# A change to a kernel

A Trainium2 kernel in Tile. Each change is traced through the code before it is run; then its result is given, and at the end why.

## The inputs

From the reference program:

~~~python
D_MODEL = 1024
BATCH = 1
SEQ = 512
DEPTH = 2
N_MIXERS = 2
EPS = 1e-6
HYENA_ORDER = 2
HYENA_EMB_DIM = 33
HYENA_BANDS = (HYENA_EMB_DIM - 1) // 2
HYENA_FILTER_HIDDEN = 64
HYENA_SHORT_CONV = 3
HYENA_FAST_DECAY_PCT = 0.3
HYENA_SLOW_DECAY_PCT = 1.5
HYENA_DECAY_TARGET = 1e-2
HYENA_N_DIRS = 2
MLA_HEADS = 8
QK_NOPE = 128
QK_ROPE = 64
V_HEAD = 128
Q_LORA = 256
KV_LORA = 128
ROPE_THETA = 10000.0
Q_BLOCK = 128
SOFTMAX_SCALE = 1.0 / math.sqrt(QK_NOPE + QK_ROPE)
N_EXPERTS = 16
EXPERT_FF = 1024
EC_CAPACITY_FACTOR = 2
kernel_name = 'hybrid_hyena_mla_ecmoe_encoder'
~~~

The reference program's inputs, by name, type and shape:

~~~text
x: float32 [1, 512, 1024]
c: float32 [1, 1024]
positions: int32 [1, 512]
ada_w: float32 [2, 1024, 6144]
ada_b: float32 [2, 6144]
norm_mix_g: float32 [2, 1024]
norm_ffn_g: float32 [2, 1024]
hy_w_in: float32 [1, 1024, 3072]
hy_b_in: float32 [1, 3072]
hy_conv_w: float32 [1, 3, 3072]
hy_conv_b: float32 [1, 3072]
hy_f_w1: float32 [1, 33, 64]
hy_f_b1: float32 [1, 64]
hy_f_w2: float32 [1, 64, 64]
hy_f_b2: float32 [1, 64]
hy_f_w3: float32 [1, 64, 2048]
hy_f_freq: float32 [1, 64]
hy_f_bias: float32 [1, 1, 1024]
hy_w_out: float32 [1, 1024, 1024]
hy_b_out: float32 [1, 1024]
mla_w_in: float32 [1, 1024, 448]
mla_q_norm_g: float32 [1, 256]
mla_w_qb: float32 [1, 256, 1536]
mla_kv_norm_g: float32 [1, 128]
mla_w_kvb: float32 [1, 128, 2048]
mla_w_out: float32 [1, 1024, 1024]
moe_w_router: float32 [2, 1024, 16]
moe_w_gate: float32 [2, 16, 1024, 1024]
moe_w_up: float32 [2, 16, 1024, 1024]
moe_w_down: float32 [2, 16, 1024, 1024]
final_norm_g: float32 [1024]
~~~

## The kernel

This version passes the check below. Parts that the changes do not touch are left out, as marked.

~~~python
import math
from contextlib import ExitStack
import concourse.bass as bass
import concourse.tile as tile
# ... lines 5 to 10 stand in the diff
AF = mybir.ActivationFunctionType
OP = mybir.AluOpType
AX = mybir.AxisListType
P = 128
D = 1024
T = 512
NC = T // P
KD = D // P
HL = 512
EPS = 1e-6
NE = 16
CAP = 64
FF = 1024
HEADS = 8
SM_SCALE = 1.0 / math.sqrt(192.0)
TWO_PI = 2.0 * math.pi
MAGIC = 12582912.0
PI_A = 6.28125
PI_B = 0.0019340515136718750
PI_C = TWO_PI - PI_A - PI_B
def build(tc, ins, out, dbg=None):
    nc = tc.nc
    ctx = ExitStack()
    with ctx:
        _build(ctx, tc, nc, ins, out, dbg)
# ... lines 36 to 50 stand in the diff
        return psp.tile([P, HL], FT, name=name, tag="bk")
    def tap(name, ap):
        if dbg and name in dbg:
            nc.sync.dma_start(dbg[name], ap)
    def dram(name):
# ... lines 56 to 61 stand in the diff
    wf = sm.tile([P, 2, 64], FT, name="wf")
    V.memset(wf, 0.0)
    load(wf[0:33, 0, :], dram("hy_f_w1")[0])
    load(wf[0:64, 1, :], dram("hy_f_w2")[0])
    fb = sm.tile([64, 3], FT, name="fb")
    with nc.allow_non_contiguous_dma(reason="small columns"):
        for i, n in enumerate(("hy_f_b1", "hy_f_b2", "hy_f_freq")):
            load(fb[:, i:i + 1], dram(n)[0].rearrange("(p o) -> p o", o=1))
    v2 = t2("v2", [P, P])
    load(v2[0:8], dram("c")[0].rearrange("(a p) -> a p", p=P))
    load(v2[8:24], dram("norm_mix_g").rearrange("l (a p) -> (l a) p", p=P))
    load(v2[24:40], dram("norm_ffn_g").rearrange("l (a p) -> (l a) p", p=P))
    load(v2[40:42], dram("mla_q_norm_g")[0].rearrange("(a p) -> a p", p=P))
    load(v2[42:43], dram("mla_kv_norm_g")[0].rearrange("(a p) -> a p", p=P))
    v3 = t2("v3", [P, P])
    load(v3[4:100], dram("ada_b").rearrange("l (a p) -> (l a) p", p=P))
    pos_i = sm.tile([4, P], I32, name="pos_i")
    load(pos_i, dram("positions")[0].rearrange("(a p) -> a p", p=P))
    V.tensor_copy(v3[0:4], pos_i)
    v1 = t2("v1", [P, P])
    load(v1[0:24], dram("hy_b_in")[0].rearrange("(a p) -> a p", p=P))
    load(v1[24:96], dram("hy_conv_w")[0].rearrange("w (a p) -> (w a) p", p=P))
    load(v1[96:120], dram("hy_conv_b")[0].rearrange("(a p) -> a p", p=P))
    fbias = t4([P, D], "fbias")
    load(fbias[0:1], dram("hy_f_bias")[0])
    tq = sm.tile([P, 4], FT, name="tq")
    load(tq, dram("k_tq"))
    dl = t4([P, D], "dl")
    load(dl, dram("k_delta").rearrange("(o n) -> o n", o=1).to_broadcast([P, D]))
    w3s = slot([P, 2048], "w3s")
    V.memset(w3s, 0.0)
    load(w3s[0:64, :], dram("hy_f_w3")[0])
    dft = slot([P, 4, 4, P], "dft")
    load(dft, dram("k_dft").rearrange("s r q m -> q s r m"))
    Cm, Sm, IC, IS = (dft[:, i] for i in range(4))
    ada_q = []
    ada_acc = {}
    def ada_load(l, g, k):
        w_v = dram("ada_w")[l].rearrange("(k p) n -> p k n", p=P)
        w = slot([P, 2048], "ada_w")
        load(w, w_v[:, k, g * 2048:(g + 1) * 2048])
        ada_q.append((l, g, k, w))
    for k in range(4):
        ada_load(0, 0, k)
    x_sb = per.tile([P, NC, D], FT, name="x_sb")
# ... lines 107 to 116 left out
    ident = per.tile([P, P], FT, name="ident")
# ... lines 118 to 121 left out
    G.iota(iota1, pattern=[[1, CAP]], base=1, channel_multiplier=0, allow_small_or_imprecise_dtypes=True)
# ... lines 123 to 125 left out
    G.iota(tri, pattern=[[1, P]], base=0, channel_multiplier=-1, allow_small_or_imprecise_dtypes=True)
    V.tensor_scalar(tri, tri, 0.0, None, op0=OP.is_ge)
# ... lines 128 to 131 left out
    Sn = t2("Sn", [P, 4, P])
# ... lines 133 to 145 left out
    b_in = cols1[:, 0:24]
    cw = [cols1[:, 24 + 24 * i:48 + 24 * i] for i in range(3)]
    cb = cols1[:, 96:120]
    gmix = [cols2[:, 8 + 8 * l:16 + 8 * l] for l in range(2)]
    gffn = [cols2[:, 24 + 8 * l:32 + 8 * l] for l in range(2)]
# ... lines 151 to 153 left out
    mods = {}
    def ada_step():
# ... lines 156 to 159 left out
        for j in range(4):
            TE.matmul(acc[32 * j:32 * j + 32, :], csr[:, k, :], w[:, j * HL:(j + 1) * HL],
                      start=(k == 0), stop=(k == KD - 1))
        if k == KD - 1:
            row = t2("adarow")
            S.copy(row, acc)
            return lambda: ada_cols(l, g, row)
        return None
    def ada_cols(l, g, row):
        pt = bank("adat")
        for i in range(4):
            TE.transpose(pt[:, i * P:(i + 1) * P], row[:, i * P:(i + 1) * P], ident)
        col = per.tile([P, 4, 4], FT, name=f"mod{l}{g}")
        o = l * 48 + g * 16
        V.tensor_add(col, pt.rearrange("p (i j x) -> p j i x", i=4, x=32)[:, :, :, 0],
                     ab[:, o:o + 16].rearrange("p (j i) -> p j i", i=4))
        mods[l, g] = col.rearrange("p j i -> p (j i)")
    def bcast_cols(col8):
        dst = per.tile([P, D], FT, name="gbc", tag="gbc")
        for h in range(2):
            pb = bank("bc")
            for i in range(4):
                k = h * 4 + i
                dg = sm.tile([P, P], FT, name="dgp", tag="dgp", bufs=2)
                V.tensor_scalar(dg, ident, col8[:, k:k + 1], None, op0=OP.mult)
                TE.matmul(pb[:, i * P:(i + 1) * P], ones, dg, start=True, stop=True)
            S.copy(dst[:, h * HL:(h + 1) * HL], pb)
        return dst
    def scale_cols(col8, g, name):
        a = per.tile([P, KD], FT, name=name)
        V.scalar_tensor_tensor(a, col8, 1.0, g, op0=OP.add, op1=OP.mult)
        return a
    def rstd_of(src, n, width, name):
        ss = sm.tile([P, n], FT, name=name + "_ss")
        for c in range(n):
            scr = t2("scr").bitcast(BF16)
            S.activation(scr[:, 0:width], src(c), AF.Square, accum_out=ss[:, c:c + 1])
        r = sm.tile([P, n], FT, name=name + "_r")
        V.tensor_scalar(r, ss, 1.0 / width, EPS, op0=OP.mult, op1=OP.add)
        G.tensor_tensor(r, r, half[:, 0:n], op=OP.pow)
        return r
    def diags(r, n):
        dg = t2("dg", [P, 4, P])
        for c in range(n):
# ... lines 204 to 223 stand in the diff
        V.tensor_scalar(kf, kf, MAGIC, None, op0=OP.add)
        V.tensor_scalar(kf, kf, -MAGIC, None, op0=OP.add)
        V.scalar_tensor_tensor(dst, kf, -PI_A, a, op0=OP.mult, op1=OP.add)
        V.scalar_tensor_tensor(dst, kf, -PI_B, dst, op0=OP.mult, op1=OP.add)
        if shift:
            V.tensor_scalar(dst, dst, shift, None, op0=OP.add)
        V.scalar_tensor_tensor(dst, kf, -PI_C, dst, op0=OP.mult, op1=OP.add)
        V.tensor_scalar(dst, dst, math.pi, -math.pi, op0=OP.min, op1=OP.max)
    cur = zf
    for i in range(2):
        pb = bank("f")
        TE.matmul(pb[0:64, :], wf[:, i, :], cur, start=True, stop=True)
        ang = t2("fang")
        V.tensor_scalar(ang[0:64], pb[0:64, :], fb[:, i:i + 1], fb[:, 2:3], op0=OP.add, op1=OP.mult)
        red = t2("fred")
        reduce_angle(red[0:64], ang[0:64], 0.0, [64, HL])
        cur = t2("fh")
        V.memset(cur, 0.0)
        S.activation(cur[0:64], red[0:64], AF.Sin)
    S.activation(csr, cols2[:, 0:8, None].to_broadcast([P, KD, 32]), AF.Silu)
    hfb = [[slot([P, 4, HL], f"hfb{d}{h}") for h in range(2)] for d in range(2)]
    for r in range(4):
        dec = t4([P, D], "dec")
        S.activation(dec, dl, AF.Exp, scale=tq[:, r:r + 1])
        for h in range(2):
            sl = slice(h * HL, (h + 1) * HL)
            pair = []
            for d in range(2):
                pb = bank("f3")
                TE.matmul(pb, cur[:, r * P:(r + 1) * P], w3s[:, d * D + h * HL:d * D + (h + 1) * HL], start=True, stop=True)
                dst = t2("fd") if r % 2 == 0 else hfb[d][h][:, r, :]
                V.tensor_mul(dst, pb, dec[:, sl])
                pair.append(dst)
            if r == 0:
                V.tensor_add(pair[0][0:1], pair[0][0:1], fbias[0:1, sl])
                V.memset(pair[1][0:1], 0.0)
            if r % 2 == 0:
                G.tensor_tensor(hfb[0][h][:, r, :], pair[0], pair[1], op=OP.add)
                V.tensor_tensor(hfb[1][h][:, r, :], pair[0], pair[1], op=OP.subtract)
        ada_step()
        if r % 2:
# ... lines 265 to 325 stand in the diff
            if fins:
                fins.pop(0)()
            if ada_q:
                f = ada_step()
# ... lines 330 to 421 stand in the diff
        V.tensor_mul(tm, pb, g1bc[:, sl])
        V.tensor_add(x_sb[:, c, sl], x_sb[:, c, sl], tm)
    def load_wo(w_dram):
        w_v = w_dram.rearrange("(k p) n -> p k n", p=P)
        ws = []
        for a in range(4):
            w = slot([P, 2, D], "wo")
# ... lines 429 to 443 stand in the diff
        def __init__(self, l):
            self.items = [(l, n, e, a) for e in range(NE) for n in ("moe_w_gate", "moe_w_up", "moe_w_down") for a in range(4)]
            self.tiles = []
        def fetch(self, n):
            while len(self.tiles) < min(n, len(self.items)):
                l, name, e, a = self.items[len(self.tiles)]
                w = slot([P, 2, FF], "w")
                load(w, dram(name)[l, e].rearrange("(k p) n -> p k n", p=P)[:, 2 * a:2 * a + 2, :])
                self.tiles.append(w)
        def get(self, e, m):
            self.fetch((e * 3 + m + 1) * 4)
            ts = self.tiles[(e * 3 + m) * 4:(e * 3 + m) * 4 + 4]
            return lambda k: ts[k // 2][:, k % 2, :]
    def moe_prep(l, A2, B2):
        wra = t2("wra", [P, KD, 32])
        V.memset(wra, 0.0)
        TT(wra[:, :, 0:NE], wrs[:, l], A2[:, :, None].to_broadcast([P, KD, NE]), op=OP.mult)
        B2r = t4([P, KD, P], "B2r")
        V.tensor_copy(B2r, B2[:, :, None].to_broadcast([P, KD, P]))
        pbz = bank("rb")
        for k in range(KD):
            TE.matmul(pbz[:, 0:NE], B2r[:, k, :], wrs[:, l, k, :], start=(k == 0), stop=(k == KD - 1))
        rb = sm.tile([P, NE], FT, name="rbias")
        V.tensor_copy(rb, pbz[:, 0:NE])
        return wra, rb
    def x1T_chunk(xT, ss, c):
        for kh in range(2):
            pt = bank("x1t")
            for i in range(4):
                k = kh * 4 + i
                TE.transpose(pt[:, i * P:(i + 1) * P], x_sb[:, c, k * P:(k + 1) * P], ident)
            (V.tensor_copy if kh else S.copy)(xT[kh][:, :, c * P:(c + 1) * P], pt.rearrange("p (i q) -> p i q", i=4))
        scr = t2("scr").bitcast(BF16)
        S.activation(scr[:, 0:D], x_sb[:, c, :], AF.Square, accum_out=ss[:, c:c + 1])
    def rstd_fin(ss):
        r = sm.tile([P, NC], FT, name="xn_r")
# ... lines 480 to 486 stand in the diff
        for rr in range(2):
            for j in range(4):
                k = rr * 4 + j
                TE.matmul(pl[32 * j:32 * j + 32, :], wra[:, k, :], xT[k // 4][:, k % 4, :], start=(rr == 0), stop=(rr == 1))
        part = t2("lpart")
        V.tensor_copy(part, pl)
        pl2 = bank("lg2")
        for c in range(NC):
            TE.matmul(pl2[:, c * NE:(c + 1) * NE], part[:, c * P:(c + 1) * P], sel16, start=True, stop=True)
        lg = sm.tile([P, NC, NE], FT, name="lgt")
        for c in range(NC):
            V.scalar_tensor_tensor(lg[:, c, :], pl2[:, c * NE:(c + 1) * NE], r[:, c:c + 1], rb, op0=OP.mult, op1=OP.add)
        mx = sm.tile([P, NC], FT, name="lmx")
        V.tensor_reduce(out=mx, in_=lg, op=OP.max, axis=AX.X)
        TT(lg, lg, mx[:, :, None].to_broadcast([P, NC, NE]), op=OP.subtract)
        S.activation(lg, lg, AF.Exp)
        V.tensor_reduce(out=mx, in_=lg, op=OP.add, axis=AX.X)
        V.reciprocal(mx, mx)
        TT(lg, lg, mx[:, :, None].to_broadcast([P, NC, NE]), op=OP.mult)
        pa = bank("aff")
        for c in range(NC):
            TE.transpose(pa[0:NE, c * P:(c + 1) * P], lg[:, c, :], ident)
# ... lines 509 to 514 stand in the diff
            V.match_replace(out=aff[0:NE], in_to_replace=v8, in_values=aff[0:NE], imm_value=-1.0)
        V.tensor_scalar(aff[0:NE], aff[0:NE], 0.0, None, op0=OP.is_lt)
        pm = bank("pm")
        for c in range(NC):
            TE.transpose(pm[:, c * NE:(c + 1) * NE], aff[0:NE, c * P:(c + 1) * P], ident[0:NE, 0:NE])
        mT = sm.tile([P, NC, NE], FT, name="mT")
        mTf = mT.rearrange("p c e -> p (c e)")
        V.tensor_copy(mTf, pm[:, 0:NC * NE])
        pf = bank("pf")
        TE.matmul(pf[:, 0:NC * NE], tri, mTf, start=True, stop=False)
        for c in range(1, NC):
            TE.matmul(pf[:, c * NE:NC * NE], ones, mTf[:, 0:(NC - c) * NE], start=False, stop=(c == NC - 1))
        sv = sm.tile([P, NC, NE], FT, name="sv")
        V.tensor_mul(sv.rearrange("p c e -> p (c e)"), pf[:, 0:NC * NE], mTf)
        xn = [slot([P, 2, D], "xn2") for _ in range(2)]
        for c in range(NC):
            S.activation(xn[c // 2][:, c % 2, :], x_sb[:, c, :], AF.Copy, scale=r[:, c:c + 1])
        gb = []
        def gather(pr):
            ohT = t2("ohT", [P, NC, 2, CAP])
            TT(ohT, iota1[:, None, None, :].to_broadcast([P, NC, 2, CAP]),
               sv[:, :, 2 * pr:2 * pr + 2, None].to_broadcast([P, NC, 2, CAP]), op=OP.is_equal)
            xs = t4([P, KD, P], "xs")
            for kh in range(2):
                pg = bank("pg")
                for i in range(4):
                    k = kh * 4 + i
# ... lines 542 to 544 left out
                for i in range(4):
                    k = kh * 4 + i
                    if i % 2:
                        V.tensor_scalar(xs[:, k, :], pg[:, i * P:(i + 1) * P], A2[:, k:k + 1], B2[:, k:k + 1], op0=OP.mult, op1=OP.add)
                    else:
                        S.activation(xs[:, k, :], pg[:, i * P:(i + 1) * P], AF.Identity, bias=B2[:, k:k + 1], scale=A2[:, k:k + 1])
            return ohT, xs
        def scatter_hots(pr, ohT):
            og = t4([P, NC, 3, CAP], "og")
            TT(og[:, :, 0:2], ohT, lg[:, :, 2 * pr:2 * pr + 2, None].to_broadcast([P, NC, 2, CAP]), op=OP.mult)
            V.tensor_copy(og[:, :, 2], og[:, :, 0])
            oh = []
            for sw in range(2):
                po = bank("oh")
# ... lines 559 to 578 left out
        def hid_T(sg):
# ... lines 580 to 582 left out
            hT = t2("hT", [P, 4, 2, CAP])
            S.copy(hT.rearrange("p i f c -> p (i f c)"), ph)
            return hT
        def down(e, q, hT, pye):
            wd = ws.get(e, 2)
            for k in range(KD):
                f, i = divmod(k, 4)
                for dh in range(2):
                    po = 64 * (q ^ dh)
                    TE.matmul(pye[dh][po:po + 64, :], hT[:, i, f, :], wd(k)[:, dh * HL:(dh + 1) * HL],
                              start=(k == 0), stop=(k == KD - 1))
        def scatter(pye, oh, last):
            yes = []
            for dh in range(2):
                ye = t2("ye")
                V.tensor_mul(ye, pye[dh], gb[0][:, dh * HL:(dh + 1) * HL])
                yes.append(ye)
            for c in range(NC):
                for dh in range(2):
                    pb = bank("sc")
                    TE.matmul(pb, oh[dh][:, c * P:(c + 1) * P], yes[dh], start=True, stop=True)
                    sl = slice(dh * HL, (dh + 1) * HL)
                    V.tensor_add(x_sb[:, c, sl], x_sb[:, c, sl], pb)
# ... lines 606 to 608 left out
        gb.append(bcast_cols(g2))
        for pr in range(NE // 2):
            ohT, xs = cur_g
            pye = [bank("pye") for _ in range(2)]
# ... lines 613 to 616 left out
            hT = hid_T(sg)
            down(2 * pr, 0, hT, pye)
            sg = gate_up(2 * pr + 1, xs, 1)
            hT = hid_T(sg)
            down(2 * pr + 1, 1, hT, pye)
            lastc = None
            if pr + 1 == NE // 2:
                ss = sm.tile([P, NC], FT, name="xss", tag="xss", bufs=2)
                def lastc(c):
                    scr = t2("scr").bitcast(BF16)
                    S.activation(scr[:, 0:D], x_sb[:, c, :], AF.Square, accum_out=ss[:, c:c + 1])
# ... lines 628 to 638 stand in the diff
    G.tensor_mul(bo, bo, g1bc)
    for c in range(NC):
        G.tensor_add(x_sb[:, c, :], x_sb[:, c, :], bo)
# ... lines 642 to 676 stand in the diff
    angf = ang.rearrange("p c f -> p (c f)")
    rot = t2("rot", [P, 2, NC, 32])
    sn, co = rot[:, 0], rot[:, 1]
    for dst, sh in ((sn, 0.0), (co, math.pi / 2)):
# ... lines 681 to 694 stand in the diff
    dq = diags(rq, NC)
    lat = slot([P, 3, T], "lat")
    for i in (2, 0, 1):
        pt = bank("lat")
        for c in range(NC):
            TE.matmul(pt[:, c * P:(c + 1) * P], a_sb[:, c, i * P:(i + 1) * P], (dq, dq, dk)[i][:, c, :], start=True, stop=True)
        V.tensor_scalar(lat[:, i, :], pt, (gq[:, 0:1], gq[:, 1:2], gkv)[i], None, op0=OP.mult)
    def rope(dst, src, n, c):
        cb_ = co[:, c, None, None, :].to_broadcast([P, n, 2, 32])
        sb_ = sn[:, c, None, None, :].to_broadcast([P, n, 2, 32])
        tc_, ts_ = t2("rc", [P, HL // 64, 2, 32]), t2("rs", [P, HL // 64, 2, 32])
        TT(tc_[:, 0:n], src, cb_, op=OP.mult)
# ... lines 707 to 712 stand in the diff
        for h in range(2):
# ... lines 714 to 726 stand in the diff
        for k in range(2):
            pe_v = wqs[k].rearrange("p (h x) -> p h x", x=192)[:, :, 128:192]
# ... lines 729 to 758 stand in the diff
    LOOK = 2
# ... lines 760 to 769 stand in the diff
        pe = t2("pe")
        S.activation(pe, pb, AF.Exp, scale=SM_SCALE, bias=st[:, 0:1], accum_out=st[:, 1:2])
        V.reciprocal(st[:, 2:3], st[:, 1:2])
        V.tensor_scalar(pe, pe, st[:, 2:3], None, op0=OP.mult)
        return pe
    def probs_T(i, pe):
        hd, qc = divmod(i, NC)
        if qc == 0:
            pTs[hd] = slot([P, NC, T], "pT")
        pt = bank("pt")
        for kc in range(NC):
            TE.transpose(pt[:, kc * P:(kc + 1) * P], pe[:, kc * P:(kc + 1) * P], ident)
        V.tensor_copy(pTs[hd][:, :, qc * P:(qc + 1) * P], pt.rearrange("p (i q) -> p i q", i=4))
    def values(hd):
# ... lines 784 to 796 stand in the diff
            probs_T(j, pes.pop(j))
# ... lines 798 to 808 stand in the diff
    load(fg, dram("final_norm_g").rearrange("(o n) -> o n", o=1).to_broadcast([P, D]))
    rf = rstd_fin(ss)
    o_v = out[0].rearrange("(c p) d -> p c d", p=P)
    for c in range(NC):
        V.scalar_tensor_tensor(x_sb[:, c, :], x_sb[:, c, :], rf[:, c:c + 1], fg, op0=OP.mult, op1=OP.mult)
        load(o_v[:, c], x_sb[:, c])
def shape_constants():
    import numpy as np
    f32 = np.float32
    L = T
    th = math.pi * (2 * np.arange(P) + 1) / 1024.0
# ... lines 820 to 830 left out
    order = n.reshape(-1)
    k_zf = np.ascontiguousarray(z[order].T)
    lo = math.log(1e-2) / 0.3
    hi = math.log(1e-2) / 1.5
    k_delta = np.abs(np.linspace(lo, hi, D, dtype=f32))
    k_tq = np.ascontiguousarray(-t[n].T)
    k_invf = (f32(10000.0) ** (-np.arange(0, 64, 2, dtype=f32) / f32(64))).astype(f32)
    return {"k_dft": k_dft, "k_zf": k_zf, "k_delta": k_delta, "k_tq": k_tq, "k_invf": k_invf}
_INS = ['x', 'c', 'positions', 'ada_w', 'ada_b', 'norm_mix_g', 'norm_ffn_g', 'hy_w_in', 'hy_b_in', 'hy_conv_w',
        'hy_conv_b', 'hy_f_w1', 'hy_f_b1', 'hy_f_w2', 'hy_f_b2', 'hy_f_w3', 'hy_f_freq', 'hy_f_bias', 'hy_w_out',
        'hy_b_out', 'mla_w_in', 'mla_q_norm_g', 'mla_w_qb', 'mla_kv_norm_g', 'mla_w_kvb', 'mla_w_out',
# ... lines 842 to 858 left out
~~~

## The check

Each version is built for the chip and then run in the instruction-level simulator with its race detector on. The run must end, and the outputs must be finite and agree with the reference within bounds. A version can fail by a data race, a semaphore race, a deadlock, NaN or inf, wrong values, a read of memory that it has not written, or a refusal by the build. The simulator fills memory that was never written with NaN and refuses most reads of bytes that still belong to an earlier tile. Tile gives a tile its slot at its first write; tiles of one tag take their slots in the order in which the code first writes them, while other ready work may be reordered; a deadlock over slots is found when the kernel is built. The race detector takes semaphore waits and drains, with what follows from them, as order. Queue order serves between TensorE's matmuls and transposes, except in the row-tile case below; on another engine it does not order a compute instruction's write after an earlier compute instruction's read, whatever the distance. It also counts as data races, when nothing orders them, two engines on one PSUM bank and 32-partition quadrant, reads included; two matmuls from different row tiles of one tiling mode into one bank and quadrant; and two Pool instructions in which different Q7 cores both read or both write the same 16 partitions, the cores being counted from each operand's start partition. A wait on an engine's compute instruction covers its earlier compute instructions. Most reads of SBUF or PSUM bytes last written under another tensor's name are refused, padding included.

## Change 1, to the kernel above

~~~diff
--- before.py
+++ after.py
@@ -5,6 +5,7 @@
 from concourse import mybir
 from concourse.masks import make_identity
 FT = mybir.dt.float32
+FR = mybir.dt.float32r
 BF16 = mybir.dt.bfloat16
 I32 = mybir.dt.int32
 U32 = mybir.dt.uint32
@@ -36,15 +37,15 @@
 def _build(ctx, tc, nc, I, out, dbg):
     V, S, G, TE = nc.vector, nc.scalar, nc.gpsimd, nc.tensor
     per = ctx.enter_context(tc.tile_pool(name="per", bufs=1))
-    big = ctx.enter_context(tc.tile_pool(name="big", bufs=18))
-    med = ctx.enter_context(tc.tile_pool(name="med", bufs=3))
-    t2p = ctx.enter_context(tc.tile_pool(name="t2p", bufs=11))
+    big = ctx.enter_context(tc.tile_pool(name="big", bufs=17))
+    med = ctx.enter_context(tc.tile_pool(name="med", bufs=4))
+    t2p = ctx.enter_context(tc.tile_pool(name="t2p", bufs=12))
     sm = ctx.enter_context(tc.tile_pool(name="sm", bufs=1))
     psp = ctx.enter_context(tc.tile_pool(name="psp", bufs=8, space=bass.MemoryType.PSUM))
-    def slot(shape, name):
-        return big.tile(shape, FT, name=name, tag="S")
-    def t2(name, shape=None):
-        return t2p.tile(shape or [P, HL], FT, name=name, tag="t2")
+    def slot(shape, name, dt=FT):
+        return big.tile(shape, dt, name=name, tag="S")
+    def t2(name, shape=None, dt=FT):
+        return t2p.tile(shape or [P, HL], dt, name=name, tag="t2")
     def t4(shape, name):
         return med.tile(shape, FT, name=name, tag="t4")
     def bank(name="bk"):
@@ -56,6 +57,15 @@
         return I[name]
     TT = V.tensor_tensor
     load = nc.sync.dma_start
+    def split(hi, lo, src):
+        S.copy(hi, src)
+        TT(lo, src, hi.bitcast(FT), op=OP.subtract)
+    def mm3(ps, terms):
+        n = len(terms)
+        for i, (ah, al, bh, bl) in enumerate(terms):
+            TE.matmul(ps, ah, bh, start=(i == 0), stop=False)
+            TE.matmul(ps, ah, bl, start=False, stop=False)
+            TE.matmul(ps, al, bh, start=False, stop=(i == n - 1))
     zf = t2("zf")
     V.memset(zf, 0.0)
     load(zf[0:33, :], dram("k_zf"))
@@ -204,20 +214,16 @@
             V.tensor_scalar(dg[:, c, :], ident, r[:, c:c + 1], None, op0=OP.mult)
         return dg
     def normed_T(A, B, dg):
-        hs = []
-        for kh in range(2):
-            hT = slot([P, 4, T], "hmT")
-            hs.append(hT)
-            for i in range(4):
-                k = kh * 4 + i
-                pt = bank("hmt")
-                for c in range(NC):
-                    TE.matmul(pt[:, c * P:(c + 1) * P], x_sb[:, c, k * P:(k + 1) * P], dg[:, c, :], start=True, stop=True)
-                if k % 2:
-                    V.tensor_scalar(hT[:, i, :], pt, A[:, k:k + 1], B[:, k:k + 1], op0=OP.mult, op1=OP.add)
-                else:
-                    S.activation(hT[:, i, :], pt, AF.Identity, bias=B[:, k:k + 1], scale=A[:, k:k + 1])
-        return lambda k: hs[k // 4][:, k % 4, :]
+        hi = [slot([P, 4, T], "hmh", FR) for _ in range(2)]
+        lo = [slot([P, 4, T], "hml", FR) for _ in range(2)]
+        for k in range(KD):
+            pt = bank("hmt")
+            for c in range(NC):
+                TE.matmul(pt[:, c * P:(c + 1) * P], x_sb[:, c, k * P:(k + 1) * P], dg[:, c, :], start=True, stop=True)
+            full = t2("hmf")
+            V.tensor_scalar(full, pt, A[:, k:k + 1], B[:, k:k + 1], op0=OP.mult, op1=OP.add)
+            split(hi[k // 4][:, k % 4, :], lo[k // 4][:, k % 4, :], full)
+        return lambda k: (hi[k // 4][:, k % 4, :], lo[k // 4][:, k % 4, :])
     def reduce_angle(dst, a, shift, shape):
         kf = t2("kf")[0:shape[0], 0:shape[1]]
         V.tensor_scalar(kf, a, 1.0 / TWO_PI, shift / TWO_PI, op0=OP.mult, op1=OP.add)
@@ -265,61 +271,60 @@
             ada_step()
     NQ = 4
     QW = D // NQ
-    def butterflies(E, dst):
-        e = [E(r) for r in range(4)]
-        ab_, cd = [], []
-        for i, o in ((0, ab_), (1, cd)):
-            cp = t2("ecp")
-            S.copy(cp, e[i + 2])
-            for op in (OP.add, OP.subtract):
-                t = t2("bf", [P, 2, QW])
-                TT(t.rearrange("p s n -> p (s n)"), e[i], cp, op=op)
-                o.append(t)
-        (a, bb), (c, d) = ab_, cd
-        TT(dst[:, 0], a, c, op=OP.add)
-        TT(dst[:, 1], a, c, op=OP.subtract)
+    def butterflies(b01, b23, dst):
+        cp = t2("ecp")
+        S.copy(cp, b23)
+        sm_, df = t2("bsum", [P, 2, 2, P]), t2("bdif", [P, 2, 2, P])
+        TT(sm_.rearrange("p a s n -> p (a s n)"), b01, cp, op=OP.add)
+        TT(df.rearrange("p a s n -> p (a s n)"), b01, cp, op=OP.subtract)
+        TT(dst[:, 0], sm_[:, 0], sm_[:, 1], op=OP.add)
+        TT(dst[:, 1], sm_[:, 0], sm_[:, 1], op=OP.subtract)
+        bb, d = df[:, 0], df[:, 1]
         TT(dst[:, 2, 0], bb[:, 0], d[:, 1], op=OP.subtract)
         TT(dst[:, 2, 1], bb[:, 1], d[:, 0], op=OP.add)
         TT(dst[:, 3, 0], bb[:, 0], d[:, 1], op=OP.add)
         TT(dst[:, 3, 1], bb[:, 1], d[:, 0], op=OP.subtract)
     Ks = []
-    def filter_quarter(q):
-        h, o = divmod(q * QW, HL)
-        sl = slice(o, o + QW)
-        def EK(r):
+    def filter_chunk(ch):
+        h, o = divmod(ch * P, HL)
+        sl = slice(o, o + P)
+        if ch % 2 == 0:
+            Ks.append(slot([P, 2, 4, 2, P], "K"))
+        pbs = [bank("ek") for _ in range(2)]
+        for r in range(4):
             rb = (4 - r) % 4
-            pb = bank("ek")
+            pc_, ps_ = (pbs[r // 2][:, (r % 2) * 256 + j * P:(r % 2) * 256 + (j + 1) * P] for j in range(2))
             if r % 2 == 0:
-                TE.matmul(pb[:, 0:QW], Cm[:, r, :], hfb[0][h][:, r, sl], start=True, stop=True)
-                TE.matmul(pb[:, QW:], Sm[:, r, :], hfb[1][h][:, r, sl], start=True, stop=True)
+                TE.matmul(pc_, Cm[:, r, :], hfb[0][h][:, r, sl], start=True, stop=True)
+                TE.matmul(ps_, Sm[:, r, :], hfb[1][h][:, r, sl], start=True, stop=True)
             else:
-                TE.matmul(pb[:, 0:QW], Cm[:, r, :], hfb[0][h][:, r, sl], start=True, stop=False)
-                TE.matmul(pb[:, 0:QW], Cm[:, rb, :], hfb[1][h][:, rb, sl], start=False, stop=True)
-                TE.matmul(pb[:, QW:], Sm[:, r, :], hfb[0][h][:, r, sl], start=True, stop=False)
-                TE.matmul(pb[:, QW:], Sn[:, rb, :], hfb[1][h][:, rb, sl], start=False, stop=True)
-            return pb
-        kt = slot([P, 4, 2, QW], f"K{q}")
-        butterflies(EK, kt)
-        Ks.append(kt)
-    filter_quarter(0)
+                TE.matmul(pc_, Cm[:, r, :], hfb[0][h][:, r, sl], start=True, stop=False)
+                TE.matmul(pc_, Cm[:, rb, :], hfb[1][h][:, rb, sl], start=False, stop=True)
+                TE.matmul(ps_, Sm[:, r, :], hfb[0][h][:, r, sl], start=True, stop=False)
+                TE.matmul(ps_, Sn[:, rb, :], hfb[1][h][:, rb, sl], start=False, stop=True)
+        butterflies(pbs[0], pbs[1], Ks[-1][:, ch % 2])
+    filter_chunk(0)
+    filter_chunk(1)
     ada_step()
-    filter_quarter(1)
+    filter_chunk(2)
     fin = ada_step()
     r0 = rstd_of(lambda c: x_sb[:, c, :], NC, D, "xn")
     dg0 = diags(r0, NC)
-    filter_quarter(2)
+    filter_chunk(3)
     fin()
     sh1, sc1 = mods[0, 0][:, 0:8], mods[0, 0][:, 8:16]
     A1 = scale_cols(sc1, gmix[0], "A1")
-    filter_quarter(3)
+    for ch in range(4, KD):
+        filter_chunk(ch)
+    w1b = per.tile([P, 24], FT, name="w1b")
+    V.tensor_mul(w1b, cw[1], b_in)
+    V.tensor_add(w1b, w1b, cb)
     win_v = dram("hy_w_in")[0].rearrange("(k p) n -> p k n", p=P)
     def load_win(col):
         w = slot([P, KD, QW], "win")
         load(w, win_v[:, :, col:col + QW])
         return w
-    def load_quarter(q):
-        return [load_win(o + q * QW) for o in (2 * D, D, 0)]
-    todo = [(0, 1, k) for k in range(KD)] + [(0, 2, k) for k in range(KD)] + [(1, g, k) for g in range(3) for k in range(KD)]
+    todo = [(0, g, k) for g in (1, 2) for k in range(KD)]
     fins = []
     def fill(n):
         for _ in range(n):
@@ -330,92 +335,104 @@
                 if f:
                     fins.append(f)
     def conv_chunk(w, wi, cc, dst):
+        ws = slot([P, 2, KD, P], "wsp", FR)
+        split(ws[:, 0], ws[:, 1], w[:, :, wi * P:(wi + 1) * P])
         pb = bank("u")
-        for k in range(KD):
-            TE.matmul(pb, w[:, k, wi * P:(wi + 1) * P], hm(k), start=(k == 0), stop=(k == KD - 1))
+        mm3(pb, [(ws[:, 0, k], ws[:, 1, k], *hm(k)) for k in range(KD)])
         pd = t2("pad", [P, T + 2])
         G.memset(pd[:, 0:T + 2:T + 1], 0.0)
         S.activation(pd[:, 1:T + 1], pb, AF.Identity, bias=b_in[:, cc:cc + 1])
-        V.tensor_scalar(dst, pd[:, 1:T + 1], cw[1][:, cc:cc + 1], cb[:, cc:cc + 1], op0=OP.mult, op1=OP.add)
+        S.activation(dst, pb, AF.Identity, bias=w1b[:, cc:cc + 1], scale=cw[1][:, cc:cc + 1])
         V.scalar_tensor_tensor(dst, pd[:, 0:T], cw[0][:, cc:cc + 1], dst, op0=OP.mult, op1=OP.add)
         V.scalar_tensor_tensor(dst, pd[:, 2:T + 2], cw[2][:, cc:cc + 1], dst, op0=OP.mult, op1=OP.add)
-    def z_T(zt, z, i):
+    def z_T(z):
         pz = bank("pz")
         zv = z.rearrange("p (q r) -> p r q", r=4)
         for r in range(4):
             TE.transpose(pz[:, r * P:(r + 1) * P], zv[:, r, :], ident)
-        S.copy(zt[:, :, i * P:(i + 1) * P], pz.rearrange("p (r q) -> p r q", r=4))
-    def z_dft(q, zt):
-        def EZ(r):
-            pb = bank("ez")
-            TE.matmul(pb[:, 0:QW], Cm[:, r, :], zt[:, r, :], start=True, stop=True)
-            TE.matmul(pb[:, QW:], Sm[:, r, :], zt[:, r, :], start=True, stop=True)
-            return pb
-        Pz = slot([P, 4, 2, QW], "Pz")
-        butterflies(EZ, Pz)
-        K = Ks[q]
-        M = slot([P, 4, 2, QW], "Mz")
-        Y = slot([P, 4, 2, QW], "Yz")
+        zt = t2("zt", [P, 4, P])
+        S.copy(zt.rearrange("p r n -> p (r n)"), pz)
+        return zt
+    def z_dft(ch, zt):
+        pbs = [bank("ez") for _ in range(2)]
+        for r in range(4):
+            for j, M in ((0, Cm), (1, Sm)):
+                o = (r % 2) * 256 + j * P
+                TE.matmul(pbs[r // 2][:, o:o + P], M[:, r, :], zt[:, r, :], start=True, stop=True)
+        Pz = t4([P, 4, 2, P], "Pz")
+        butterflies(pbs[0], pbs[1], Pz)
+        K = Ks[ch // 2][:, ch % 2]
+        M = t4([P, 4, 2, P], "Mz")
+        Y = t4([P, 4, 2, P], "Yz")
         TT(M, Pz, K, op=OP.mult)
         TT(Y[:, :, 0], M[:, :, 0], M[:, :, 1], op=OP.subtract)
         TT(M[:, :, 0], Pz[:, :, 0], K[:, :, 1], op=OP.mult)
         TT(M[:, :, 1], Pz[:, :, 1], K[:, :, 0], op=OP.mult)
         TT(Y[:, :, 1], M[:, :, 0], M[:, :, 1], op=OP.add)
-        Sg = M
+        Sg, Gz = M, Pz
         TT(Sg[:, 0::2], Y[:, 0::2], Y[:, 1::2], op=OP.add)
         TT(Sg[:, 1::2], Y[:, 0::2], Y[:, 1::2], op=OP.subtract)
-        TT(Y[:, 0], Sg[:, 0], Sg[:, 2], op=OP.add)
-        TT(Y[:, 2], Sg[:, 0], Sg[:, 2], op=OP.subtract)
-        TT(Y[:, 1, 0], Sg[:, 1, 0], Sg[:, 3, 1], op=OP.add)
-        TT(Y[:, 1, 1], Sg[:, 1, 1], Sg[:, 3, 0], op=OP.subtract)
-        TT(Y[:, 3, 0], Sg[:, 1, 0], Sg[:, 3, 1], op=OP.subtract)
-        TT(Y[:, 3, 1], Sg[:, 1, 1], Sg[:, 3, 0], op=OP.add)
-        return Y
-    def inverse(Gq, ch):
-        i = ch % 2
+        gt = TT if ch >= 6 else G.tensor_tensor
+        gt(Gz[:, 0], Sg[:, 0], Sg[:, 2], op=OP.add)
+        gt(Gz[:, 2], Sg[:, 0], Sg[:, 2], op=OP.subtract)
+        gt(Gz[:, 1, 0], Sg[:, 1, 0], Sg[:, 3, 1], op=OP.add)
+        gt(Gz[:, 1, 1], Sg[:, 1, 1], Sg[:, 3, 0], op=OP.subtract)
+        gt(Gz[:, 3, 0], Sg[:, 1, 0], Sg[:, 3, 1], op=OP.subtract)
+        gt(Gz[:, 3, 1], Sg[:, 1, 1], Sg[:, 3, 0], op=OP.add)
+        return Gz
+    yTs = []
+    def inverse(ch, Gz, x0):
         py = bank("py")
         for r in range(4):
             for g, M in ((0, IC), (1, IS)):
-                TE.matmul(py[:, r * P:(r + 1) * P], Gq[:, r, g, i * P:(i + 1) * P], M[:, r, :],
-                          start=(g == 0), stop=(g == 1))
-        yv = yT[ch // 4][:, ch % 4, :].rearrange("p (q r) -> p r q", r=4)
-        V.tensor_mul(yv, py.rearrange("p (r q) -> p r q", r=4), yv)
-    wq_next = load_quarter(0)
+                TE.matmul(py[:, r * P:(r + 1) * P], Gz[:, r, g], M[:, r, :], start=(g == 0), stop=(g == 1))
+        if ch % 2 == 0:
+            yTs.append(slot([P, 2, 2, T], "yT", FR))
+        xv = x0.rearrange("p (q r) -> p r q", r=4)
+        TT(xv, py.rearrange("p (r q) -> p r q", r=4), xv, op=OP.mult)
+        split(yTs[-1][:, ch % 2, 0], yTs[-1][:, ch % 2, 1], x0)
+    raws = {}
+    order = [(o, q) for q in range(NQ) for o in (2, 1, 0)]
+    def fetch_raw(n):
+        while len(raws) < min(n, len(order)):
+            o, q = order[len(raws)]
+            raws[o, q] = load_win(o * D + q * QW)
+            for _ in range(1 + len(raws) % 2):
+                if todo and len(raws) > 2:
+                    ada_load(*todo.pop(0))
+    fetch_raw(2)
     hm = normed_T(A1, sh1, dg0)
-    yT = [slot([P, 4, T], f"yT{i}") for i in range(2)]
     pend = []
     for q in range(NQ):
-        wv, wx, w0 = wq_next
-        for a in todo[10 * q:10 * q + 5]:
-            ada_load(*a)
-        if q + 1 < NQ:
-            wq_next = load_quarter(q + 1)
-        for a in todo[10 * q + 5:10 * q + 10]:
-            ada_load(*a)
-        zt = t4([P, 4, QW], "zt")
-        zq = []
+        zs, x0s = [], []
+        for i in range(2):
+            fetch_raw(3 * q + 2 + i)
+            ch = 2 * q + i
+            cv = t2("cv")
+            conv_chunk(raws[2, q], i, 16 + ch, cv)
+            if pend and q + 1 == NQ:
+                inverse(*pend.pop(0))
+            fill(1)
+            cx = t2("cx")
+            fetch_raw(3 * q + 3 + i)
+            conv_chunk(raws[1, q], i, 8 + ch, cx)
+            V.tensor_mul(cv, cv, cx)
+            zs.append(cv)
+            if pend:
+                inverse(*pend.pop(0))
+            if i:
+                zt = z_T(zs[0])
+            fill(1)
         for i in range(2):
             ch = 2 * q + i
-            cv = t2("cv")
-            conv_chunk(wv, i, 16 + ch, cv)
-            if zq:
-                z_T(*zq.pop())
+            fetch_raw(3 * q + 4 + i)
+            x0 = t2("x0")
+            conv_chunk(raws[0, q], i, ch, x0)
+            Gz = z_dft(ch, zt)
+            if i == 0:
+                zt = z_T(zs[1])
+            pend.append((ch, Gz, x0))
             fill(1)
-            cx = t2("cx")
-            conv_chunk(wx, i, 8 + ch, cx)
-            z = t2("z")
-            V.tensor_mul(z, cv, cx)
-            zq.append((zt, z, i))
-            if pend:
-                inverse(pend[0], ch - 2)
-            fill(1)
-        conv_chunk(w0, 0, 2 * q, yT[q // 2][:, (2 * q) % 4, :])
-        z_T(*zq.pop())
-        fill(2)
-        Gq = z_dft(q, zt)
-        conv_chunk(w0, 1, 2 * q + 1, yT[q // 2][:, (2 * q + 1) % 4, :])
-        fill(2)
-        pend = [Gq]
     def add_gated(c, h, pb, g1bc):
         sl = slice(h * HL, (h + 1) * HL)
         tm = t2("tm")
@@ -429,15 +446,41 @@
             load(w, w_v[:, 2 * a:2 * a + 2, :])
             ws.append(w)
         return ws
-    def out_proj(lhs, ws, g1bc, after):
-        for c in range(NC):
-            for h in range(2):
+    def split_wo(ws):
+        wh, wl = [], []
+        for w in ws:
+            h, lo = slot([P, 2, D], "woh", FR), slot([P, 2, D], "wol", FR)
+            split(h, lo, w)
+            wh.append(h)
+            wl.append(lo)
+        return wh, wl
+    def out_proj(lhs, ws, g1bc, mid, after):
+        wh, wl = ws
+        def term(k, c, h):
+            ah, al = lhs(k)
+            cs_, hs_ = slice(c * P, (c + 1) * P), slice(h * HL, (h + 1) * HL)
+            return ah[:, cs_], al[:, cs_], wh[k // 2][:, k % 2, hs_], wl[k // 2][:, k % 2, hs_]
+        def part(pb, c, h, ks):
+            for k in ks:
+                ah, al, bh, bl = term(k, c, h)
+                TE.matmul(pb, ah, bh, start=(k == 0), stop=False)
+                TE.matmul(pb, ah, bl, start=False, stop=False)
+                TE.matmul(pb, al, bh, start=False, stop=(k == KD - 1))
+        ch = [(c, h) for c in range(NC) for h in range(2)]
+        first = {}
+        for c, h in ch[:4]:
+            first[c, h] = bank("po")
+            part(first[c, h], c, h, range(KD - 2))
+        mid()
+        for c, h in ch:
+            if (c, h) in first:
+                pb = first[c, h]
+                part(pb, c, h, range(KD - 2, KD))
+            else:
                 pb = bank("po")
-                for k in range(KD):
-                    TE.matmul(pb, lhs(k)[:, c * P:(c + 1) * P], ws[k // 2][:, k % 2, h * HL:(h + 1) * HL],
-                              start=(k == 0), stop=(k == KD - 1))
-                add_gated(c, h, pb, g1bc)
-            if c:
+                part(pb, c, h, range(KD))
+            add_gated(c, h, pb, g1bc)
+            if c and h:
                 after(c - 1)
         after(NC - 1)
     class WeightStream:
@@ -480,7 +523,7 @@
         V.tensor_scalar(r, ss, 1.0 / D, EPS, op0=OP.mult, op1=OP.add)
         G.tensor_tensor(r, r, half[:, 0:NC], op=OP.pow)
         return r
-    def moe(l, A2, B2, g2, prep, xT, ss, ws):
+    def moe(l, A2, B2, g2, prep, xT, ss, ws, window=None):
         wra, rb = prep
         r = rstd_fin(ss)
         pl = bank("lg")
@@ -509,6 +552,8 @@
         aff = t2("aff")
         V.tensor_copy(aff[0:NE], pa[0:NE, :])
         tap(f"aff{l}", aff[0:NE])
+        if window:
+            window()
         for i in range(CAP // 8):
             v8 = sm.tile([NE, 8], FT, name="v8", bufs=2)
             V.max(out=v8, in_=aff[0:NE])
@@ -628,11 +673,12 @@
             scatter(pye, oh, lastc)
             cur_g = nxt
         return ss
-    wos = load_wo(dram("hy_w_out")[0])
+    while todo:
+        ada_load(*todo.pop(0))
+    wos = split_wo(load_wo(dram("hy_w_out")[0]))
     stream0 = WeightStream(0)
-    for f in fins:
-        f()
-    fins.clear()
+    while ada_q or fins:
+        fill(1)
     g1bc = bcast_cols(mods[0, 1][:, 0:8])
     bo = t4([P, D], "bo")
     load(bo, dram("hy_b_out").to_broadcast([P, D]))
@@ -642,35 +688,43 @@
     A2 = scale_cols(mods[0, 2][:, 0:8], gffn[0], "A2")
     B2 = mods[0, 1][:, 8:16]
     prep = moe_prep(0, A2, B2)
-    while ada_q:
-        fill(1)
-    fill(1)
-    inverse(pend[0], 6)
-    inverse(pend[0], 7)
-    tap("yT", yT[0])
-    stream0.fetch(10)
+    stream0.fetch(8)
+    for k in range(KD):
+        ada_load(1, 0, k)
     xT = [slot([P, 4, T], "x1T") for _ in range(2)]
     ss = sm.tile([P, NC], FT, name="xss", tag="xss", bufs=2)
-    out_proj(lambda k: yT[k // 4][:, k % 4, :], wos, g1bc, lambda c: x1T_chunk(xT, ss, c))
+    def last_inverses():
+        while pend:
+            inverse(*pend.pop(0))
+    out_proj(lambda k: (yTs[k // 2][:, k % 2, 0], yTs[k // 2][:, k % 2, 1]), wos, g1bc, last_inverses,
+             lambda c: x1T_chunk(xT, ss, c))
     tap("x1", x_sb)
-    ss = moe(0, A2, B2, mods[0, 2][:, 8:16], prep, xT, ss, stream0)
+    def ada_window():
+        while ada_q or fins:
+            fill(1)
+    ss = moe(0, A2, B2, mods[0, 2][:, 8:16], prep, xT, ss, stream0, ada_window)
     tap("x2", x_sb)
-    m10, m11, m12 = (mods[1, g] for g in range(3))
+    m10 = mods[1, 0]
     A1b = scale_cols(m10[:, 8:16], gmix[1], "A1b")
-    A2b = scale_cols(m12[:, 0:8], gffn[1], "A2b")
-    B2b = m11[:, 8:16]
     win1 = []
     for a in range(2):
         w = slot([P, 4, 448], "mwin")
         load(w, dram("mla_w_in")[0].rearrange("(k p) n -> p k n", p=P)[:, 4 * a:4 * a + 4, :])
         win1.append(w)
+    for k in range(3):
+        ada_load(1, 1, k)
+    wkv = slot([P, 2048], "mwkv")
+    load(wkv, dram("mla_w_kvb")[0])
     wqs = []
     for a in range(2):
         w = slot([P, 1536], "mwq")
         load(w, dram("mla_w_qb")[0][a * P:(a + 1) * P, :])
         wqs.append(w)
-    wkv = slot([P, 2048], "mwkv")
-    load(wkv, dram("mla_w_kvb")[0])
+    todo = [(1, 1, k) for k in range(3, KD)] + [(1, 2, k) for k in range(KD)]
+    def ada_more(n):
+        for _ in range(n):
+            if todo:
+                ada_load(*todo.pop(0))
     ang = t2("ang", [P, NC, 32])
     for c in range(NC):
         V.tensor_scalar(ang[:, c, :], ivf, pos_c[:, c:c + 1], None, op0=OP.mult)
@@ -681,14 +735,21 @@
         df = dst.rearrange("p c f -> p (c f)")
         reduce_angle(df, angf, sh, [P, NC * 32])
         S.activation(df, df, AF.Sin)
-    g1bc = bcast_cols(m11[:, 0:8])
-    hm = normed_T(A1b, m10[:, 0:8], diags(rstd_fin(ss), NC))
+    win_s = []
+    for w in win1:
+        h, lo = slot([P, 4, 448], "mwh", FR), slot([P, 4, 448], "mwl", FR)
+        split(h, lo, w)
+        win_s.append((h, lo))
+    dg1 = diags(rstd_fin(ss), NC)
+    fill(3)
+    hm = normed_T(A1b, m10[:, 0:8], dg1)
+    ada_more(5)
     a_sb = slot([P, NC, 448], "a_sb")
     for c in range(NC):
         pb = bank("a")
-        for k in range(KD):
-            TE.matmul(pb[:, 0:448], hm(k)[:, c * P:(c + 1) * P], win1[k // 4][:, k % 4, :], start=(k == 0), stop=(k == KD - 1))
+        mm3(pb[:, 0:448], [(*(t[:, c * P:(c + 1) * P] for t in hm(k)), *(t[:, k % 4, :] for t in win_s[k // 4])) for k in range(KD)])
         S.copy(a_sb[:, c, :], pb[:, 0:448])
+        fill(1)
     rk = rstd_of(lambda c: a_sb[:, c, 256:384], NC, 128, "kv")
     rq = rstd_of(lambda c: a_sb[:, c, 0:256], NC, 256, "q")
     dk = diags(rk, NC)
@@ -707,6 +768,7 @@
         TT(ts_[:, 0:n], src, sb_, op=OP.mult)
         TT(dst[:, :, 0], tc_[:, 0:n, 0], ts_[:, 0:n, 1], op=OP.subtract)
         TT(dst[:, :, 1], tc_[:, 0:n, 1], ts_[:, 0:n, 0], op=OP.add)
+    fill(2)
     vt = [slot([P, 2, D], "vt") for _ in range(2)]
     wv_v = wkv.rearrange("p (h s x) -> p h s x", h=8, s=2)[:, :, 1, :]
     for c in range(NC):
@@ -714,13 +776,11 @@
             pb = bank("v")
             TE.matmul(pb.rearrange("p (h x) -> p h x", x=P), lat[:, 2, c * P:(c + 1) * P], wv_v[:, 4 * h:4 * h + 4, :], start=True, stop=True)
             S.copy(vt[c // 2][:, c % 2, h * HL:(h + 1) * HL], pb)
-    kp2 = t4([P, 2, T], "kp2")
-    V.memset(kp2, 0.0)
     kr = t2("kr", [P, NC, 2, 2, 32])
     for c in range(NC):
         rope(kr[:, c, 0:1], a_sb[:, c, 384:448].rearrange("p (n s f) -> p n s f", n=1, s=2), 1, c)
         V.tensor_copy(kr[:, c, 1], kr[:, c, 0])
-    qpT = slot([P, 4, T], "qpT")
+    qps = [slot([P, 4, T], "qps", FR) for _ in range(2)]
     qrs = []
     for c in range(NC):
         pb = bank("qpe")
@@ -729,30 +789,40 @@
             TE.matmul(pb.rearrange("p (h x) -> p h x", x=64), lat[:, k, c * P:(c + 1) * P], pe_v, start=(k == 0), stop=(k == 1))
         qr = t2("qr", [P, 8, 2, 32])
         rope(qr, pb.rearrange("p (n s f) -> p n s f", s=2, f=32), 8, c)
-        qrs.append(qr)
+        qd = t4([P, 8, 2, 64], "qd")
+        S.copy(qd, qr.rearrange("p n s f -> p n (s f)")[:, :, None, :].to_broadcast([P, 8, 2, 64]))
+        qrs.append(qd)
     def head_qk(hd):
-        qn, kn = t2("qn"), t2("kn")
+        res = []
         pb = bank("qn")
         for k in range(2):
             TE.matmul(pb, wqs[k][:, hd * 192:hd * 192 + 128], lat[:, k, :], start=(k == 0), stop=(k == 1))
-        S.copy(qn, pb)
+        res.append(pb)
         pb = bank("kn")
         TE.matmul(pb, wkv[:, hd * 256:hd * 256 + 128], lat[:, 2, :], start=True, stop=True)
-        S.copy(kn, pb)
-        return qn, kn
+        res.append(pb)
+        out_ = []
+        for pb in res:
+            h, lo = t2("qkh", None, FR), t2("qkl", None, FR)
+            split(h, lo, pb)
+            out_ += [h, lo]
+        return out_
     hqk = {0: head_qk(0)}
     pk = bank("kpe")
     for c in range(NC):
         TE.transpose(pk[:, c * P:(c + 1) * P], kr[:, c].rearrange("p n s f -> p (n s f)"), ident)
-    V.tensor_copy(kp2[0:64, 0, :], pk[0:64, :])
-    V.tensor_copy(kp2[64:128, 1, :], pk[64:128, :])
+    kph, kpl = t2("kph", None, FR), t2("kpl", None, FR)
+    split(kph, kpl, pk)
     for c in range(NC):
-        pt = bank("qpt")
-        qf = qrs[c].rearrange("p n s f -> p (n s f)")
-        for i in range(4):
-            TE.transpose(pt[:, i * P:(i + 1) * P], qf[:, i * P:(i + 1) * P], ident)
-        V.tensor_copy(qpT[:, :, c * P:(c + 1) * P], pt.rearrange("p (i q) -> p i q", i=4))
-    oT = [slot([P, 4, T], "oT") for _ in range(2)]
+        for g in range(2):
+            pt = bank("qpt")
+            for i in range(4):
+                TE.transpose(pt[:, i * P:(i + 1) * P], qrs[c][:, 4 * g + i].rearrange("p a f -> p (a f)"), ident)
+            dst = qps[g][:, :, c * P:(c + 1) * P]
+            pv = pt.rearrange("p (i q) -> p i q", i=4)
+            S.copy(dst, pv)
+            TT(dst[64:128], pv[64:128], dst[64:128].bitcast(FT), op=OP.subtract)
+    oT = []
     wos = load_wo(dram("mla_w_out")[0])
     stream1 = WeightStream(1)
     pTs = {}
@@ -760,10 +830,14 @@
     def scores(i):
         hd, qc = divmod(i, NC)
         qs = slice(qc * P, (qc + 1) * P)
-        qn, kn = hqk[hd]
+        qh, ql, kh, kl = hqk[hd]
         pb = bank("s")
-        TE.matmul(pb, qn[:, qs], kn, start=True, stop=False)
-        TE.matmul(pb, qpT[:, hd // 2, qs], kp2[:, hd % 2, :], start=False, stop=True)
+        qp = qps[hd // 4][:, hd % 4, qs]
+        TE.matmul(pb, qh[:, qs], kh, start=True, stop=False)
+        TE.matmul(pb, qh[:, qs], kl, start=False, stop=False)
+        TE.matmul(pb, ql[:, qs], kh, start=False, stop=False)
+        TE.matmul(pb, qp, kph, start=False, stop=False)
+        TE.matmul(pb, qp, kpl, start=False, stop=True)
         st = sm.tile([P, 3], FT, name="st", bufs=4)
         V.tensor_reduce(out=st[:, 0:1], in_=pb, op=OP.max, axis=AX.X)
         V.tensor_scalar(st[:, 0:1], st[:, 0:1], -SM_SCALE, None, op0=OP.mult)
@@ -784,13 +858,18 @@
         po = bank("o")
         for kc in range(NC):
             TE.matmul(po, vt[kc // 2][:, kc % 2, hd * P:(hd + 1) * P], pTs[hd][:, kc, :], start=(kc == 0), stop=(kc == NC - 1))
-        S.copy(oT[hd // 4][:, hd % 4, :], po)
+        if hd % 2 == 0:
+            oT.append(slot([P, 2, 2, T], "oT", FR))
+        split(oT[-1][:, hd % 2, 0], oT[-1][:, hd % 2, 1], po)
     pes = {}
     n = HEADS * NC
     for i in range(n + LOOK + 1):
         if i < n:
             if i % NC == 2 and i // NC + 1 < HEADS:
                 hqk[i // NC + 1] = head_qk(i // NC + 1)
+            if i % 2:
+                ada_more(1)
+                fill(1)
             pes[i] = scores(i)
         j = i - LOOK
         if 0 <= j < n:
@@ -798,11 +877,20 @@
         j -= 1
         if j >= 0 and j % NC == NC - 1:
             values(j // NC)
+    while todo or ada_q or fins:
+        ada_more(1)
+        fill(1)
+    m11, m12 = mods[1, 1], mods[1, 2]
+    A2b = scale_cols(m12[:, 0:8], gffn[1], "A2b")
+    B2b = m11[:, 8:16]
+    wos = split_wo(wos)
+    g1bc = bcast_cols(m11[:, 0:8])
     prep = moe_prep(1, A2b, B2b)
-    stream1.fetch(14)
+    stream1.fetch(10)
     xT = [slot([P, 4, T], "x1T") for _ in range(2)]
     ss = sm.tile([P, NC], FT, name="xss", tag="xss", bufs=2)
-    out_proj(lambda k: oT[k // 4][:, k % 4, :], wos, g1bc, lambda c: x1T_chunk(xT, ss, c))
+    out_proj(lambda k: (oT[k // 2][:, k % 2, 0], oT[k // 2][:, k % 2, 1]), wos, g1bc, lambda: None,
+             lambda c: x1T_chunk(xT, ss, c))
     tap("x3", x_sb)
     ss = moe(1, A2b, B2b, m12[:, 8:16], prep, xT, ss, stream1)
     fg = t4([P, D], "fg")
~~~

### Trace

1. The diff, in order.
- Adds FR. Pools: `big` 18 to 17, `med` 3 to 4, `t2p` 11 to 12. `slot` and `t2` take a dtype. `split` and `mm3` are new.
- `normed_T`: four FR slots (hmh, hml) and t2 "hmf" replace two slots.
- `butterflies`, `filter_chunk`: eight 128-column chunks, two banks each, four K slots.
- `w1b` is new; `todo` now holds 16 loads.
- `conv_chunk`: slot "wsp"; the middle tap moves to ScalarE.
- `z_T`, `z_dft`: t2 "zt", t4 Pz/Mz/Yz, six Pool ops into Gz. `inverse` splits into yTs, one S slot per two channel chunks.
- `fetch_raw` and the reordered q loop.
- `split_wo` (8 FR slots); `out_proj` with four early partial banks and `mid`; a `window` in `moe`.
- Before the first MoE: `stream0.fetch(8)`, eight ada loads for (1,0), inverses 6 and 7 inside `mid`.
- Layer 1: split mwin, ada loads spread through attention, qps/qd/kph/kpl, oT in four slots, `stream1.fetch(10)`.

2. Space. An S slot is 2048 fp32 = 8192 B, t4 is 4096 B, t2 is about 2056 B ([P, 514]) before padding. The change is -8192 + 4096 + about 2100, so the total shrinks even with `w1b` (96 B). wsp, K, yT and oT are all 2048 elements and qd is 1024, so each fits its tag.

3. Operands. `split` writes hi on ScalarE, then lo as `src - hi.bitcast(FT)` on VectorE. With `src` in PSUM ("qkh", "kph", oT) there is only one PSUM input, within the rule of the Trainium skill's PSUM page. The Pool ops read M and write Pz, both SBUF t4 tiles, all starting at partition 0, so each Q7 core keeps its own partitions.

4. Are the rope terms right? `qd` repeats each head's 64 values, so after the transpose both row halves hold q. `S.copy(dst, pv)` leaves hi everywhere, and `TT(dst[64:128], ...)` turns the upper half into lo. k is duplicated by `kr[:, c, 1]`. Then qp·kph + qp·kpl = (qh+ql)(kh+kl), which is the full product.

5. Middle tap: w1b = cw1*b_in + cb, and `dst = cw1*pb + w1b` equals cw1*(pb+b_in)+cb. The pad still uses zeros at columns 0 and 513. Values agree.

6. Does `med` with 4 slots hold? In q=1, i=0 and i=1 of the first inner loop pop chunks 0 and 1, so `pend` is empty before the second. z_dft(2) takes Pz, M, Y (3) and leaves Gz. z_dft(3) then has 1 + 3 = 4. In q=3 both 4 and 5 are popped at i=0, again empty. It fits exactly.

7. S slots in the q loop. Held: dft 1, K 4, hm 4 = 9. In q=0, i=0 `fetch_raw(2)` adds nothing. `fetch_raw(3)` makes three raws and, with len 3, two ada loads; wsp adds one: 9+3+2+1 = 15 of 17. In q=1 the peak is three raws, two ada and one wsp; K0 is gone after q=0 and yT0 has come with inverse(0), so 15 again. For q=3, K3 + yT0..2 keep the same 4. The loop fits.

8. After the loop: `pend` is [6, 7], since `pend.append` ran for both and nothing popped them. `yTs` has three tiles (chunks 0 to 5); the fourth is first written by the split of `inverse(6)`. Loads from len 3 to 12 are 2+1+2+1+2+1+2+1+2+1 = 15, so one `todo` load remains, and it runs. `load_wo` takes 4, and `split_wo` creates 8 while the 4 die. Peak: dft 1, yT 3, at most 2 ada, 8 + the last wo 1 = 15. It fits.

9. `while ada_q or fins: fill(1)` drains the ada tiles. Held now: woh/wol 8, yT0..2 3, dft 1 = 12. Next writes of tag S, in code order: w1..w8 from `stream0.fetch(8)`, eight ada_w for (1,0), yT3 in `last_inverses`, then x1T. w1..w5 fill slots 13 to 17. What frees a slot for w6?

10. dft: the "py" matmuls of inverses 6 and 7 read it without needing yT3. `TT(xv, py..., xv)` works in x0, a t2 tile, and only the split needs yT3. The early parts take four banks and py can take others, so dft may be released. w6 gets that slot. Held: 8 + 3 + 6 = 17, and w7 is still to come.

11. Can a yT or wo tile be released? Every one of yT0..2 and woh/wol is read up to c=3. The early `part(..., range(KD - 2))` covers k=0..5 only for (0,0), (0,1), (1,0), (1,1). Their k=6,7 reads `yTs[3]`, whose first write stands after w7, w8 and eight ada tiles. Could (2,0) to (3,1) run their k=0..5 early in the other four banks? Bank order forbids it: `if c and h: after(c - 1)` puts the two "x1t" banks of chunk 0 before po(2,0), and their transposes read x_sb chunk 0 after `add_gated` of po(0,*), which needs k=6,7. Those transposes cannot go first, so po(2,0) cannot be first written. The last reads of yT0..2 and woh[0..2] (wol likewise) wait for yT3.

12. Can w1..w6 go? Their readers are the MoE matmuls, which need xs, thus xT and the finished x_sb, thus yT3. This is a closed cycle: w7 waits for a slot, all 17 holders wait on yT3, and yT3 waits behind w7 in tag order.

13. Is this count merely one that the earlier code also exceeds? Its `stream1.fetch(14)` stood with wos 4 and oT 2: 20 over 18. There every oT tile was already written, so out_proj's matmuls could all finish. The x1t banks waiting for xT number at most 8, and the last po banks precede the last four of them. That released six slots for w13, w14 and xT. In layer 0 the old inverses stood before `stream0.fetch(10)`. The difference is the unwritten yT3, moved behind the fetch into `mid`.

14. Layer 1 after the change: oT 4, wo 8, fetch 10 = 22 over 17. All four oT are written before the fetch and `mid` is empty, so the release of step 13 applies: 12 go and 10 + 2 fit. No second cycle there.

15. Lines 542 to 616 in part, and the first lines of the body of `ada_step`, are not printed; the cycle does not rest on them. Values, spaces and operands that were traced hold. The slot cycle at w7 before the first out_proj is certain under tag order, and it is met when the kernel is built, before any simulated race or value. Forecast: deadlock over tag S.

Verdict before the run: it deadlocks (chance of passing: 7 in 100).

### Result

The version deadlocked.

~~~text
DeadlockException: Deadlock detected!
Tile dgp_2652 (needed by I-2653, InstTensorScalarPtr from kernel.py::194) is waiting for a slot of tag 'dgp' (without tag= or offset=, a tile's tag is its name) of pool 'sm' (bufs=2); all of that tag's slots are held by dgp_2646, dgp_2649.
Tile w_2146 (needed by I-2147, InstDMACopy from kernel.py::494) is waiting for a slot of tag 'S' of pool 'big' (bufs=17); all of that tag's slots are held by w_2134, w_2136, w_2138, w_2140, w_2142, w_2144, woh_2051, woh_2055, woh_2059, woh_2063, wol_2052, wol_2056, wol_2060, wol_2064, yT_1060, yT_1429, yT_1746.
If the tiles on a line above must be live at the same time, raise bufs= for their tag or give some of them another tag.
  line 943, in kernel: with tile.TileContext(nc) as tc:
~~~

## Trying a fix

Steps 9 to 12 found it: `w_2146` is w7, and the 17 holders of `S` are w1..w6, eight `woh`/`wol` and three `yT`. The fourth `yT` must stand before w6. Past it, eight w, eight ada and two `x1T` make 18, so one w goes too.

~~~diff
--- before.py
+++ after.py
@@ -689,7 +689,5 @@
     B2 = mods[0, 1][:, 8:16]
     prep = moe_prep(0, A2, B2)
-    stream0.fetch(8)
-    for k in range(KD):
-        ada_load(1, 0, k)
+    stream0.fetch(5)
     xT = [slot([P, 4, T], "x1T") for _ in range(2)]
     ss = sm.tile([P, NC], FT, name="xss", tag="xss", bufs=2)
@@ -697,4 +695,7 @@
         while pend:
             inverse(*pend.pop(0))
+        stream0.fetch(7)
+        for k in range(KD):
+            ada_load(1, 0, k)
     out_proj(lambda k: (yTs[k // 2][:, k % 2, 0], yTs[k // 2][:, k % 2, 1]), wos, g1bc, last_inverses,
              lambda c: x1T_chunk(xT, ss, c))
~~~

Five w fill the slots beside 8 + 3 + `dft`; the fourth `yT` takes the slot of `dft`, which w6 got in the failed run. `out_proj` can then finish and free 12 slots, exactly two w, eight ada and two `x1T`. The early partial sums and `window` stay. There is no spare slot, and layer 1, its attention tiles and all values are still unrun, so a hidden second fault remains possible. Chance of passing: 77 in 100.

The patched version passed the check.

The run confirms that the build now ends and that the outputs agree with the reference within the bounds of the check; it ran in the simulator, not on a chip. The patch removes the slot cycle and keeps the early partial sums, `mid` and `window`. It gives up part of the prefetch: `w6`, `w7` and the eight ada loads stand behind the last inverses, and w8 is left to a later fetch. No run tested `fetch(8)` in the new place, so the need for 7 rests on the count. That count takes the eight ada tiles to stay held until both `x1T` are written; the first lines of `ada_step` (156 to 159), which set up its accumulator, are left out.

## Why change 1 failed

The rule is the check's: tiles of one tag are first written in code order, so a tile on which the release of every holder depends must be first written before the slots run out. It may stand behind prefetched tiles that still fit, as the fourth `yT` stands behind w1 to w5 in the patch. Before the change, inverses 6 and 7 stood ahead of `stream0.fetch(10)` and `out_proj`, and both `yT` tiles were already written, so no prefetch could hold back a tile that the matmuls of `out_proj` read.

The message's dgp line matches the `dg` write in `bcast_cols`. Its id lies far above the weight ids, so it is likely the call `bcast_cols(g2)` in the MoE, a later victim of the same stall.

On a chip. The build stops while the instructions are being ordered, so no program exists and nothing reaches a chip.

The trace in hindsight. Steps 9 to 12 decided it and hold. The message's list of holders has no `dft`, which settles the "may be released" of step 10. Step 11 rightly asked whether later output chunks could run early, and closed that by bank order. The load count of 15 in step 8 recounts correctly. The trace did not foresee the dgp line, a second symptom. Step 14 found no second cycle in layer 1 with `stream1.fetch(10)`; the patched version keeps that line and passes, which bears it out. Step 1 speaks of six Pool ops into Gz without the exception that for chunks 6 and 7 `gt` is `TT`, on VectorE; the cycle does not rest on this.

To carry over. When first writes of one slot tag are reordered, as when a producer is moved past a prefetch, count the slots in the order of first writes, not of the tile() calls. Where the slots run out before a tile, at least one holder must be releasable without that tile or a later one of the tag.
